# A change to a kernel

A Trainium2 kernel in Tile. Each change is traced through the code before it is run; then its result is given, and at the end why.

## The inputs

From the reference program:

~~~python
D_MODEL = 1024
BATCH = 1
SEQ = 2048
DEPTH = 1
PLE_DIM = 256
MLA_HEADS = 4
QK_NOPE_DIM = 128
QK_ROPE_DIM = 64
QK_HEAD_DIM = QK_NOPE_DIM + QK_ROPE_DIM
V_HEAD_DIM = 128
Q_LORA_RANK = 256
KV_LORA_RANK = 128
ROPE_THETA = 10000.0
MLA_WIDTH = MLA_HEADS * V_HEAD_DIM
Q_BLOCK = 128
MLSTM_HEADS = 4
MLSTM_HEAD_DIM = 128
MLSTM_WIDTH = MLSTM_HEADS * MLSTM_HEAD_DIM
CONV_WIDTH = 4
CHUNK = 64
D_MIX = MLA_WIDTH + MLSTM_WIDTH
IN_SIZES = (Q_LORA_RANK, KV_LORA_RANK, QK_ROPE_DIM, MLSTM_WIDTH, MLSTM_WIDTH, MLSTM_WIDTH, MLSTM_WIDTH, MLSTM_HEADS, MLSTM_HEADS)
D_IN = sum(IN_SIZES)
D_FF = ((8 * D_MODEL + 3 * 256 - 1) // (3 * 256)) * 256
EPS = 1e-6
kernel_name = "hymba_mla_mlstm_layer"
_drawn_inputs = setup_inputs
def setup_inputs(seed: int = 0) -> dict:
    key = jax.random.key(seed)
    ks = jax.random.split(key, 26)
    f32 = jnp.float32
    def nrm(k, shape, scale):
        return jax.random.normal(k, shape, f32) * scale
    def gain(k, shape):
        return 1.0 + 0.05 * jax.random.normal(k, shape, f32)
    L = DEPTH
    x = nrm(ks[0], (BATCH, SEQ, D_MODEL), 1.0)
    p = nrm(ks[1], (DEPTH, BATCH, SEQ, PLE_DIM), 1.0)
    offset = jax.random.randint(ks[2], (BATCH, 1), 0, 1024, dtype=jnp.int32)
    positions = (offset + jnp.arange(SEQ, dtype=jnp.int32)[None, :]).astype(jnp.int32)
    return {
        "x": x,
        "p": p,
        "positions": positions,
        "attn_pre_norm": gain(ks[3], (L, D_MODEL)),
        "attn_post_norm": gain(ks[4], (L, D_MODEL)),
        "w_in": nrm(ks[5], (L, D_MODEL, D_IN), D_MODEL ** -0.5),
        "q_norm": gain(ks[6], (L, Q_LORA_RANK)),
        "kv_norm": gain(ks[7], (L, KV_LORA_RANK)),
        "w_uq": nrm(ks[8], (L, Q_LORA_RANK, MLA_HEADS * QK_HEAD_DIM), Q_LORA_RANK ** -0.5),
        "w_ukv": nrm(ks[9], (L, KV_LORA_RANK, MLA_HEADS * (QK_NOPE_DIM + V_HEAD_DIM)), KV_LORA_RANK ** -0.5),
        "conv_w": nrm(ks[10], (L, CONV_WIDTH, 2 * MLSTM_WIDTH), CONV_WIDTH ** -0.5),
        "conv_b": nrm(ks[11], (L, 2 * MLSTM_WIDTH), 0.02),
        "gate_bias_i": nrm(ks[12], (L, MLSTM_HEADS), 0.1),
        "gate_bias_f": 3.0 + nrm(ks[13], (L, MLSTM_HEADS), 0.5),
        "mlstm_norm": gain(ks[14], (L, MLSTM_WIDTH)),
        "w_out": nrm(ks[15], (L, D_MIX, D_MODEL), D_MIX ** -0.5),
        "ffn_pre_norm": gain(ks[16], (L, D_MODEL)),
        "ffn_post_norm": gain(ks[17], (L, D_MODEL)),
        "w_gate": nrm(ks[18], (L, D_MODEL, D_FF), D_MODEL ** -0.5),
        "w_up": nrm(ks[19], (L, D_MODEL, D_FF), D_MODEL ** -0.5),
        "w_down": nrm(ks[20], (L, D_FF, D_MODEL), D_FF ** -0.5),
        "w_ple_proj": nrm(ks[21], (L, PLE_DIM, D_MODEL), PLE_DIM ** -0.5),
        "w_ple_gate": nrm(ks[22], (L, D_MODEL, D_MODEL), D_MODEL ** -0.5),
    }
def setup_inputs(seed=0):
    import zlib
    import numpy as np
    out = dict(_drawn_inputs(seed))
    spreads = {}
    factors = {'q_norm': 7.204,
     'kv_norm': 4.168,
     'conv_b': 28.607,
     'gate_bias_i': 200.0,
     'gate_bias_f': 30.832,
     'mlstm_norm': 8.0}
    for name, (base, spread) in spreads.items():
        noise = np.random.default_rng([zlib.crc32(name.encode()), seed]).standard_normal(out[name].shape)
        drawn = base * np.exp(spread * noise) if base else spread * noise
        out[name] = __import__('jax').numpy.asarray(drawn.astype(out[name].dtype))
    for name, factor in factors.items():
        out[name] = (out[name] * factor).astype(out[name].dtype)
    return out
~~~

## The kernel

This version passes the check below. Parts that the changes do not touch are left out, as marked.

~~~python
import math
from contextlib import ExitStack
import concourse.bass as bass
import concourse.tile as tile
from concourse import mybir
F32 = mybir.dt.float32
F32R = mybir.dt.float32r
I32 = mybir.dt.int32
AF = mybir.ActivationFunctionType
ALU = mybir.AluOpType
AX = mybir.AxisListType
PSUM = bass.MemoryType.PSUM
DRAM = bass.MemoryType.DRAM
P = 128
D = 1024
T = 2048
TB = 512
NB = T // TB
KD = D // P
DFF = 2816
KF = DFF // P
PLE = 256
H = 4
EPS = 1e-6
QK_SCALE = 192.0 ** -0.5
DH_SCALE = 128.0 ** -0.5
NEG = -1e30
MAGIC_RSQRT = float(0x5F3759DF)
MAGIC_ROUND = 12582912.0
def two_pi_parts():
    import numpy as np
    from fractions import Fraction
    pi = Fraction("3.14159265358979323846264338327950288419716939937510582097494459")
    rest, parts = 2 * pi, []
    for _ in range(6):
        e = math.floor(math.log2(float(rest)))
        step = Fraction(2) ** (e - 10)
        part = (rest // step) * step
        parts.append(float(part))
        rest -= part
    return parts
class Layer:
    def __init__(self, ctx, tc, a):
        self.ctx, self.tc, self.nc, self.a = ctx, tc, tc.nc, a
        self.later, self.soon, self.side = [], [], []
    def pool(self, stack, name, bufs=1, space=None):
        kw = {} if space is None else {"space": space}
        return stack.enter_context(self.tc.tile_pool(name=name, bufs=bufs, reuse_waits="tile", **kw))
    def setup(self):
# ... lines 50 to 52 left out
        def const(name, shape):
            t = c.tile(shape, F32, name=name)
            nc.scalar.dma_start(out=t, in_=a[name])
            return t
# ... lines 57 to 60 left out
        self.ones = c.tile([P, P], F32, name="ones")
        nc.vector.memset(self.ones, 1.0)
        R = H * T // P
        self.cols = c.tile([P, 3, R], F32, name="g_cols")
        self.dec = c.tile([P, R], F32, name="g_dec")
        self.rmean = {}
        for n in (1024, 256, 128):
            self.rmean[n] = c.tile([P, 1], F32, name=f"rmean{n}")
# ... lines 69 to 86 left out
        self.h2 = [dt([KD, P, TB], F32, name=f"h2_{b}") for b in range(NB)]
    def tt(self, eng, out, x, y, op):
        (self.nc.gpsimd if eng == "pool" else self.nc.vector).tensor_tensor(out=out, in0=x, in1=y, op=op)
    def split(self, src, hi, lo, hi_eng="act", lo_eng="dve"):
        if hi_eng == "act":
            self.nc.scalar.copy(out=hi, in_=src)
        else:
            self.nc.vector.tensor_copy(out=hi, in_=src)
        self.tt(lo_eng, lo, src, hi.bitcast(F32), ALU.subtract)
    def mm3(self, out, w, x, start, stop):
        mm = self.nc.tensor.matmul
        mm(out, w[0], x[0], start=start, stop=False)
        mm(out, w[0], x[1], start=False, stop=False)
        mm(out, w[1], x[0], start=False, stop=stop)
    def rsqrt(self, pool, name, m, shape):
        v = self.nc.vector
        y = pool.tile(shape, F32, name=name + "_y", bufs=2)
        b = pool.tile(shape, F32, name=name + "_b", bufs=2)
        v.tensor_scalar(y.bitcast(I32), m.bitcast(I32), -0.5, MAGIC_RSQRT, ALU.mult, ALU.add)
        for _ in range(3):
            v.tensor_tensor(b, y, y, ALU.mult)
            v.scalar_tensor_tensor(b, b, -0.5, m, ALU.mult, ALU.mult)
            v.scalar_tensor_tensor(y, b, 1.5, y, ALU.add, ALU.mult)
        return y
    def rms_begin(self, pool, acc, n, name="nrm"):
        nc = self.nc
        st = self.aux()
        for j in range(4):
            nc.tensor.matmul(st[:, j:j + 1], acc[:, j * P:(j + 1) * P], self.rmean[n], start=True, stop=True)
        m = pool.tile([P, 4], F32, name=name + "_m", bufs=2)
        nc.vector.tensor_scalar(m, st[:, 0:4], EPS, None, ALU.add)
        return self.rsqrt(pool, name, m, [P, 4])
    def rms_diag(self, pool, y):
        dg = pool.tile([P, TB], F32, name="ct", bufs=self.ct_bufs).rearrange("p (a b) -> p a b", a=4)
        self.nc.vector.tensor_tensor(dg, self.ident.unsqueeze(1).broadcast_to([P, 4, P]),
                                     y.unsqueeze(2).broadcast_to([P, 4, P]), ALU.mult)
        return dg
    def rms_end(self, pool, y, dg=None):
        nc = self.nc
        if dg is None:
            dg = self.rms_diag(pool, y)
        rb = self.aux()
        nc.tensor.matmul(rb, self.ones, dg.rearrange("p a b -> p (a b)"), start=True, stop=True)
        r = pool.tile([P, TB], F32, name="nrm_r", bufs=2)
        nc.scalar.copy(out=r, in_=rb)
        return r
    def defer(self, f, hooks=1):
        self.later.append([hooks, f])
    def rms_later(self, acc, n, then, hooks=1):
        def begin():
            y = self.rms_begin(self.g, acc, n)
            dg = self.rms_diag(self.g, y)
            self.soon.append(lambda: then(self.rms_end(self.g, y, dg)))
        self.defer(begin, hooks)
    def run_later(self):
        due = []
        for x in self.later:
            x[0] -= 1
            if x[0] <= 0:
                due.append(x)
        self.later = [x for x in self.later if x[0] > 0]
        for _, f in due:
            f()
    def run_soon(self):
        todo, self.soon = self.soon, []
        for f in todo:
            f()
    def last(self, engine):
        engine = getattr(mybir.EngineType, engine)
        return next(i for i in reversed(self.nc.cur_bb.bb.instructions) if i.engine == engine)
    def after(self, engine):
        return self.tc.issue_after(self.last(engine))
    def behind(self):
        return self.after("PE")
    def tick(self):
        if self.side:
            self.side.pop(0)()
    def bank(self):
        return self.ps.tile([P, TB], F32, name="ps")
    def aux(self):
        return self.psx.tile([P, TB], F32, name="psx")
    def square_sum(self, acc, src, first, eng="pool", tag="sq"):
        nc, g = self.nc, self.g
        if first:
            nc.scalar.activation(out=acc, in_=src, func=AF.Square)
            return
        sq = g.tile([P, TB], F32, name=tag, bufs=self.sq_bufs if tag == "sq" else 2)
        nc.scalar.activation(out=sq, in_=src, func=AF.Square)
        self.tt(eng, acc, acc, sq, ALU.add)
    def acc_tile(self):
        return self.g.tile([P, TB], F32, name="acc", bufs=self.acc_bufs)
    def load(self, src, alt=False):
        name, n = ("ct", self.ct_bufs) if alt else ("ld", self.ld_bufs)
        t = self.g.tile([P, TB], F32, name=name, bufs=n)
        self.nc.sync.dma_start(out=t, in_=src)
        return t
    def x_pair(self, src, lo_eng="dve"):
        g = self.g
        hi = g.tile([P, TB], F32R, name="xh", bufs=28)
        lo = g.tile([P, TB], F32R, name="xl", bufs=28)
        self.split(src, hi, lo, "act", lo_eng)
        return hi, lo
    def w_pair(self, src, n=TB, lo_eng="dve"):
        g = self.g
        hi = g.tile([P, TB], F32R, name="wh", bufs=self.w_bufs)
        lo = g.tile([P, TB], F32R, name="wl", bufs=self.w_bufs)
        self.split(src[:, :n], hi[:, :n], lo[:, :n], "act", lo_eng)
        return hi, lo
    def w_load(self, src, n=TB):
        t = self.g.tile([P, TB], F32, name="wr", bufs=self.wr_bufs)
        self.nc.sync.dma_start(out=t[:, :n], in_=src)
        return t
    def x_ops(self, get):
        g, tt = self.g, self.tt
        ops = [[] for _ in range(7)]
        def group(kk):
            b11, b12 = get(kk, 0), get(kk, 1)
            b21, b22 = get(4 + kk, 0), get(4 + kk, 1)
            t1 = g.tile([P, TB], F32, name="tt", bufs=2)
            t2 = g.tile([P, TB], F32, name="tt", bufs=2)
# ... lines 207 to 222 left out
    def w_ops(self, w1, w2):
        g, tt = self.g, self.tt
        a11, a12 = self.w_load(w1[:, 0:512]), self.w_load(w1[:, 512:1024])
        a21, a22 = self.w_load(w2[:, 0:512]), self.w_load(w2[:, 512:1024])
        def tmp():
            return g.tile([P, TB], F32, name="st", bufs=2)
# ... lines 229 to 241 left out
    def strassen(self, xo, pairs, emit, place=None):
        nc, g, tt = self.nc, self.g, self.tt
        def ct():
            return g.tile([P, TB], F32, name="ct", bufs=self.ct_bufs)
        def prod(ps, w, x, kk, start, stop):
            s = slice(kk * P, (kk + 1) * P)
            self.mm3(ps, (w[0][:, s], w[1][:, s]), x[kk], start, stop)
        n = len(pairs)
        for j, (w1, w2) in enumerate(pairs):
            wo = self.w_ops(w1, w2)
            ps = [self.bank() for _ in range(7)]
            if j in (0, n - 1):
                for kk in range(4):
                    for i in range(7):
                        prod(ps[i], wo[i], xo[i], kk, kk == 0, kk == 3)
                        if i in (1, 3, 5):
                            with self.behind():
                                self.tick()
                    with self.behind():
                        if kk == 2:
                            self.run_soon()
                        if kk == 1:
                            self.run_later()
            else:
                for i in range(7):
                    for kk in range(4):
                        prod(ps[i], wo[i], xo[i], kk, kk == 0, kk == 3)
                    with self.behind():
                        self.tick()
                        if i in (1, 5):
                            self.run_soon()
                        if i == 3:
                            self.run_later()
            with self.behind():
                self.run_soon()
                self.run_later()
            p1, p6, p2, p7, p5, p4, p3 = ps
            c1, u2, c2, u3, c5, c22 = (ct() for _ in range(6))
            nc.scalar.copy(out=c1, in_=p1)
            tt("dve", u2, p6, c1, ALU.add)
            nc.scalar.copy(out=c2, in_=p2)
            tt("dve", u3, p7, u2, ALU.add)
            nc.scalar.copy(out=c5, in_=p5)
            for n, t, x, y, op, eng, own in ((0, 0, c2, c1, ALU.add, "pool", c1), (1, 1, p5, u3, ALU.add, "dve", c22),
                                             (1, 0, u3, p4, ALU.subtract, "dve", u3), (0, 1, p3, u2, ALU.add, "dve", u2)):
                if n == 0 and t == 1:
                    tt("pool", u2, c5, u2, ALU.add)
                out = place and place(j, n, t)
                if out is None:
                    out = own
                tt(eng, out, x, y, op)
                emit(j, n, t, out)
    def phase1(self):
        nc, a, V = self.nc, self.a, self.vecs
        st = ExitStack()
        with st:
# ... lines 298 to 304 left out
            x0, rs = self.lead()
            def ops(get):
                def unit(k, t):
                    x = get(k, t)
                    nc.vector.scalar_tensor_tensor(x, x, V[:, k:k + 1], rs[t], ALU.mult, ALU.mult)
                    return x
                return self.x_ops(unit)
            def next_x(k, t, alt=False):
                return self.load(a["xT"][k, :, (2 + t) * TB:(3 + t) * TB], alt)
            ys = {}
            def next_stats():
                for t in range(2):
                    acc = self.acc_tile()
                    for k in range(KD):
                        self.square_sum(acc, next_x(k, t), k == 0, "pool" if k % 2 else "dve")
                        yield
                    self.defer(lambda t=t, acc=acc: ys.__setitem__(t, self.rms_begin(g, acc, 1024, "ys")))
            xo = ops(lambda k, t: x0[k, t])
            last = self.last("DVE")
            rest, self.side = self.side, []
            def behind(f):
                with self.tc.issue_after(last):
                    f()
            self.side = [lambda f=f: behind(f) for f in rest]
            halo = self.project(0, xo, None, next_stats())
            while 1 not in ys:
                self.run_soon()
                self.run_later()
            lat = self.query_latents(0)
            rs = [self.rms_end(g, ys[t]) for t in range(2)]
            self.queries(0, lat)
            xo = ops(lambda k, t: next_x(k, t, k % 2))
            self.project(1, xo, halo, None)
            self.queries(1, self.query_latents(1))
    def lead(self):
        nc, a, g, V = self.nc, self.a, self.g, self.vecs
        w, n = {}, 4
        def weight(i, o):
            raw = self.w_load(a["w_in"][i][:, o * 512:(o + 1) * 512])
            if (i, o) == (3, 1):
                hi, lo = (g.tile([P, TB], F32R, name="ct", bufs=self.ct_bufs) for _ in range(2))
                self.split(raw, hi, lo, "act", "pool")
                return hi, lo
            return self.w_pair(raw, lo_eng="pool" if i % 2 else "dve")
        def tl(name, dt=F32):
            return g.tile([P, TB], dt, name=name, bufs=self.ld_bufs if name == "ld" else 28)
        pair = [(tl("xh", F32R), tl("xl", F32R)) for _ in range(KD)]
        rs, x0 = {}, {}
        for name, at in (("ld", (0, 4, 10, 14, 17)), ("xh", (1, 3, 11, 13, 2, 7)), ("xl", (5, 15, 12, 6, 16))):
            for i in at:
                x0[i % 10, i // 10] = tl(name)
        ps, acc, y = {}, {}, {}
        def arrive(t, k):
            x = x0[k, t]
            nc.sync.dma_start(out=x, in_=a["xT"][k, :, t * TB:(t + 1) * TB])
            if k == 0:
                acc[t] = g.tile([P, TB], F32, name="ct", bufs=self.ct_bufs)
            self.square_sum(acc[t], x, k == 0, "dve" if t else "pool", "cv")
        def begin(t):
            y[t] = self.rms_begin(g, acc[t], 1024)
            y[t] = y[t], self.rms_diag(g, y[t])
        def end(t):
            rs[t] = self.rms_end(g, *y[t])
        def finish(t):
            for i in (2, 3, 0, 1):
                c = g.tile([P, TB], F32, name="ct", bufs=self.ct_bufs)
                nc.vector.tensor_tensor(c, ps[t][i], rs[t], ALU.mult)
                self.latent(0, i, t, c)
        todo = {(1, 1): lambda: (end(0), finish(0)), (1, 3): lambda: begin(1), (1, 5): lambda: end(1)}
        for t in range(2):
            ps[t] = [self.bank() for _ in range(n)]
            if t:
                for k in range(KD):
                    arrive(t, k)
                begin(0)
            for k in range(KD):
                if not t:
                    arrive(t, k)
                x = x0[k, t]
# ... lines 384 to 386 left out
                for i in range(n):
                    if t == 0 and k % 4 == 0:
                        w[i, k // 4] = weight(i, k // 4)
                    s = slice(k % 4 * P, (k % 4 + 1) * P)
                    wi = w[i, k // 4]
                    self.mm3(ps[t][i], (wi[0][:, s], wi[1][:, s]), (hi, lo), k == 0, k == KD - 1)
                todo.get((t, k), lambda: None)()
                if t == 0 and k > 0 and len(self.side) > 3:
                    self.tick()
        finish(1)
        return x0, rs
    def latent(self, tb, i, t, c):
# ... lines 399 to 404 left out
        kind = "kv" if i == 2 else "q"
        first = (b, kind) not in self.acc_l
        if first:
            self.acc_l[b, kind] = self.acc_tile() if b != 1 else g.tile([P, TB], F32, name="cv", bufs=2)
        acc = self.acc_l[b, kind]
        self.square_sum(acc, c, first)
        if i == 2 or not first:
            def begin():
                self.y_l[b, kind] = self.rms_begin(self.g, acc, 128 if i == 2 else 256, "y" + kind)
            self.defer(begin)
    def put(self, ps, dst, shape=None):
        c = self.g.tile([P, TB], F32, name="ct", bufs=self.ct_bufs)
        self.nc.scalar.copy(out=c, in_=ps)
        self.nc.sync.dma_start(out=dst, in_=c if shape is None else c.rearrange("p (j d) -> p j d", j=shape))
    def keys_values(self, tb):
        nc, a, g, V = self.nc, self.a, self.g, self.vecs
        st = {}
        def normalise(t):
            b = 2 * tb + t
            hi, lo = st[t] = [g.tile([P, TB + 3], F32R, name="raw", bufs=4)[:, :TB] for _ in range(2)]
            x = self.load(self.lat_raw[b][2])
            r = self.rms_end(g, self.y_l[b, "kv"], st["d", t])
            nc.vector.scalar_tensor_tensor(x, x, V[:, 10:11], r, ALU.mult, ALU.mult)
            self.split(x, hi, lo)
        def diag(t):
            st["d", t] = self.rms_diag(g, self.y_l[2 * tb + t, "kv"])
        def weight(c0):
            raw = g.tile([P, TB], F32, name="ld", bufs=self.ld_bufs)
            nc.sync.dma_start(out=raw[:, :256], in_=a["w_ukv"][:, c0:c0 + 256])
            t = g.tile([P, TB], F32R, name="cv", bufs=2)
            hi, lo = t[:, :256], t[:, 256:]
            self.split(raw[:, :256], hi, lo)
            st["w", c0] = hi, lo
        def k_step(hh, i, t):
            w = st["w", hh * 256]
            s = slice(i * P, (i + 1) * P)
            ps = self.aux()
            self.mm3(ps, (w[0][:, s], w[1][:, s]), st[t], True, True)
            self.put(ps, self.k_n[2 * tb + t][2 * hh + i])
        def v_step(hh, t, jj):
            w = st["w", 512 + hh * 256]
            ps = self.aux()
            for j in range(2):
                s = slice((2 * jj + j) * P, (2 * jj + j + 1) * P)
                self.mm3(ps[:, j * 256:(j + 1) * 256], (st[t][0][:, s], st[t][1][:, s]), w, True, True)
            dst = self.v_n[2 * tb + t][2 * jj:2 * jj + 2, :, hh * 256:(hh + 1) * 256]
            self.put(ps, dst.rearrange("j p d -> p j d"), 2)
        steps = [lambda: (diag(0), diag(1), weight(0)), lambda: normalise(0), lambda: (normalise(1), weight(512))]
        for hh in range(2):
            for c0 in (hh * 256, 512 + hh * 256):
                for x in range(2):
                    for y in range(2):
                        f = k_step if c0 < 512 else v_step
                        after = {256: 768}.get(c0) if (x, y) == (0, 0) else {0: 256}.get(c0) if (x, y) == (1, 1) else None
                        steps.append(lambda f=f, hh=hh, x=x, y=y, w=after: (f(hh, x, y), w and weight(w)))
        return steps
    def query_latents(self, tb):
        nc, g, V = self.nc, self.g, self.vecs
        lat = []
        for t in range(2):
# ... lines 465 to 467 left out
            for i in range(2):
# ... lines 469 to 472 left out
                else:
                    tags = ("tt", "st") if t else ("cv", "acc")
                    hi, lo = (g.tile([P, TB], F32R, name=tag, bufs=2) for tag in tags)
                    self.split(x, hi, lo, "act", "pool")
                    lat[t].append((hi, lo))
        return lat
    def queries(self, tb, lat):
        nc, a, g = self.nc, self.a, self.g
        for i0 in (2, 0, 1):
            w = self.w_pair(self.w_load(a["w_uq"][:, i0 * 512:(i0 + 1) * 512]), lo_eng="pool")
            for t in range(2):
                b = 2 * tb + t
# ... lines 485 to 495 left out
                if i0 == 2:
                    cs, sn = self.angles(b)
                    for z, (x, y, op) in enumerate(((0, 1, ALU.subtract), (1, 0, ALU.add))):
                        t1 = g.tile([P, TB], F32, name="ct", bufs=self.ct_bufs)
                        t2 = g.tile([P, TB], F32, name="ct", bufs=self.ct_bufs)
# ... lines 501 to 505 left out
    def angles(self, b):
        out = []
        for z in range(2):
            t = self.g.tile([P, TB], F32, name="ld", bufs=self.ld_bufs)
            for j in range(4):
                self.nc.sync.dma_start(out=t[32 * j:32 * j + 32, :], in_=self.cs[z, 32 * b:32 * b + 32, :])
            out.append(t)
        return out
    def rope_key(self, b, cs, sn):
        nc = self.nc
        tok = slice(b * TB, (b + 1) * TB)
        kc, ks = (self.g.tile([P, TB], F32, name="ld", bufs=self.ld_bufs) for _ in range(2))
        nc.sync.dma_start(out=kc[0:64], in_=self.kg[0:64, tok])
        nc.sync.dma_start(out=ks[0:32], in_=self.kg[32:64, tok])
        nc.sync.dma_start(out=ks[32:64], in_=self.kg[0:32, tok])
        nc.vector.tensor_tensor(kc[0:64], kc[0:64], cs[0:64], ALU.mult)
        nc.gpsimd.tensor_tensor(ks[0:64], ks[0:64], sn[0:64], ALU.mult)
        nc.vector.tensor_tensor(kc[0:32], kc[0:32], ks[0:32], ALU.subtract)
        nc.vector.tensor_tensor(kc[32:64], kc[32:64], ks[32:64], ALU.add)
        nc.sync.dma_start(out=self.k_r[b], in_=kc[0:64])
    def project(self, tb, xo, halo, stats):
        nc, a, g, V = self.nc, self.a, self.g, self.vecs
        T2 = 2 * TB
        new_halo = g.tile([P, 8, 3], F32, name="halo", bufs=3)
        raws, begun, inner = {}, set(), g.tile([P, 8, 3], F32, name="halo", bufs=3)
        order = [(12, 13)] + [(4 + 2 * i, 5 + 2 * i) for i in range(4)] + [(14, 15), (16, 17), (18, 19)]
        if tb == 1:
            order = [(2, 3), (0, 1)] + order
        def place(j, n, t):
            i = order[j][n] - 4
            if 0 <= i < 8:
                raws[i, t] = g.tile([P, TB + 3], F32, name="raw", bufs=4)
                return raws[i, t][:, 3:]
        def conv(i, t):
            raw = raws.pop((i, t))
            if t or tb:
                nc.gpsimd.tensor_copy(out=raw[:, 0:3], in_=(inner if t else halo)[:, i, :])
            else:
                nc.gpsimd.memset(raw[:, 0:3], 0.0)
            cw = self.convp[:, 5 * i:5 * i + 5]
            cv = g.tile([P, TB], F32, name="cv", bufs=2)
            nc.scalar.activation(out=cv, in_=raw[:, 0:TB], func=AF.Identity, scale=cw[:, 0:1], bias=cw[:, 4:5])
            for k in range(1, 4):
                nc.vector.scalar_tensor_tensor(cv, raw[:, k:k + TB], cw[:, k:k + 1], cv, ALU.mult, ALU.add)
            nc.scalar.activation(out=cv, in_=cv, func=AF.Silu)
            nc.sync.dma_start(out=self.qk[tb][i, :, t * TB:(t + 1) * TB], in_=cv)
        def emit(j, n, t, c):
            i = order[j][n]
            at = i, t
            b = 2 * tb + t
            if tb == 1 and at == (4, 0):
                self.gates()
            if stats is not None and (n, t) != (0, 1):
                next(stats, None)
            if i < 4:
                self.latent(tb, i, t, c)
            elif i < 12:
                i -= 4
                nc.gpsimd.tensor_copy(out=(new_halo if t else inner)[:, i, :], in_=raws[i, t][:, TB:TB + 3])
                if t == 0 or i in begun:
                    conv(i, t)
                if t == 0:
                    begun.add(i)
                    if (i, 1) in raws:
                        conv(i, 1)
                if at == (10, 1):
                    self.side += 5 * [lambda: None] + self.keys_values(tb)
            elif i < 16:
                nc.sync.dma_start(out=self.vT[tb][i - 12, :, t * TB:(t + 1) * TB], in_=c)
            else:
                h = i - 16
                nc.scalar.activation(out=c, in_=c, func=AF.Sigmoid)
                nc.gpsimd.tensor_tensor(c, c, V[:, 11 + h:12 + h].broadcast_to([P, TB]), ALU.mult)
                nc.sync.dma_start(out=self.so[tb][h, :, t * TB:(t + 1) * TB], in_=c)
        w = a["w_in"]
        self.strassen(xo, [(w[p], w[q]) for p, q in order], emit, place)
        while self.side:
            self.tick()
        return new_halo
    def rope_steps(self):
        nc, a, g = self.nc, self.a, self.g
        v, stt, ts, tt = nc.vector, nc.vector.scalar_tensor_tensor, nc.vector.tensor_scalar, nc.vector.tensor_tensor
        c2 = two_pi_parts()
        f = math.factorial
        m = {}
        self.cs = self.dram.tile([2, P, TB], F32, name="cs")
        def load():
            ropec = m["ropec"] = g.tile([P, 1], F32, name="ropec")
            nc.scalar.dma_start(out=ropec, in_=a["ropec"])
            r, k, kl, kh = (g.tile([P, TB + 3], F32, name="raw", bufs=4)[:, :TB] for _ in range(4))
            pos = k.bitcast(I32)
            for b in range(NB):
                nc.scalar.dma_start(out=pos[32 * b:32 * b + 32, :],
                                    in_=a["positions"][b * TB:(b + 1) * TB].partition_broadcast(32))
            v.tensor_copy(out=r, in_=pos)
            ts(r, r, ropec[:, 0:1], None, ALU.mult)
            m["t"] = r, k, kl, kh
        def turns():
            r, k, kl, kh = m["t"]
            ts(k, r, 1.0 / (2.0 * math.pi), MAGIC_ROUND, ALU.mult, ALU.add)
            ts(k, k, MAGIC_ROUND, None, ALU.subtract)
            v.tensor_copy(out=kh.bitcast(F32R), in_=k)
            tt(kl, k, kh, ALU.subtract)
        def reduce(parts):
            r, k, kl, kh = m["t"]
            for c in parts:
                stt(r, kh, -c, r, ALU.mult, ALU.add)
                stt(r, kl, -c, r, ALU.mult, ALU.add)
        def square():
            h, co, s, z = m["t"]
            ts(h, h, 0.5, None, ALU.mult)
            tt(z, h, h, ALU.mult)
            ts(s, z, 1.0 / f(13), None, ALU.mult)
            ts(co, z, 1.0 / f(12), None, ALU.mult)
        def series(w, coefs):
            h, co, s, z = m["t"]
            x = co if w else s
            for d, sg in coefs:
                stt(x, x, sg / f(d), z, ALU.add, ALU.mult)
        def last():
            h, co, s, z = m["t"]
            stt(s, s, 1.0, h, ALU.add, ALU.mult)
            ts(co, co, 1.0, None, ALU.add)
            stt(h, s, 2.0, co, ALU.mult, ALU.mult)
            stt(z, s, -2.0, s, ALU.mult, ALU.mult)
            ts(z, z, 1.0, None, ALU.add)
            nc.scalar.dma_start(out=self.cs[0], in_=z)
            nc.scalar.dma_start(out=self.cs[1], in_=h)
        return [load, turns, lambda: reduce(c2[:3]), lambda: reduce(c2[3:]), turns, lambda: reduce(c2[:4]), square,
                lambda: series(0, ((11, -1), (9, 1), (7, -1), (5, 1), (3, -1))),
                lambda: series(1, ((10, -1), (8, 1), (6, -1), (4, 1), (2, -1))), last]
    def phase2(self):
        nc, a = self.nc, self.a
        st = ExitStack()
        with st:
# ... lines 641 to 645 left out
            self.Cst = mp.tile([P, H, 130], F32, name="Cst", bufs=2)
            nc.vector.memset(self.Cst, 0.0)
            self.mask2 = mp.tile([P, P], F32, name="mask2")
            nc.sync.dma_start(out=self.mask2, in_=a["mask_sl"])
            self.vaug = []
            for i in range(3):
                t = mp.tile([P, H, 130], F32, name=f"vaug{i}")
# ... lines 653 to 655 left out
    def gates(self):
        nc, a, gp = self.nc, self.a, self.g
        v, act = nc.vector, nc.scalar.activation
        NC = T // P
        R = H * NC
        def g(name, shape=(R, P)):
            return gp.tile(list(shape), F32, name="g_" + name, bufs=1)
        rows = []
        for _ in range(2):
            x = gp.tile([P, 4, P], F32, name="ct", bufs=self.ct_bufs)
# ... lines 666 to 668 left out
        self.rd = self.dram.tile([2, R, P], F32, name="g_rd")
# ... lines 670 to 684 left out
        ag = self.dram.tile([2, R], F32, name="g_ag")
# ... lines 686 to 697 left out
        md = self.dram.tile([3, R], F32, name="g_md")
# ... lines 699 to 718 left out
    def mlstm(self, gi):
        nc, mp = self.nc, self.mp
        v, mm = nc.vector, nc.tensor.matmul
        NC = T // P
        half, o2 = divmod(gi * 256, 2 * TB)
        b, off = divmod(gi * 256, TB)
        def bank():
            return self.psM.tile([P, TB], F32, name="ps_m")
        qk = mp.tile([P, 8, 256], F32, name="qk", bufs=2)
        nc.sync.dma_start(out=qk, in_=self.qk[half].rearrange("i p t -> p i t")[:, :, o2:o2 + 256])
        so = mp.tile([P, H, 256], F32, name="so", bufs=1)
        nc.sync.dma_start(out=so, in_=self.so[half].rearrange("h p t -> p h t")[:, :, o2:o2 + 256])
        vt = mp.tile([P, H, 256], F32, name="vt", bufs=1)
        nc.sync.dma_start(out=vt, in_=self.vT[half].rearrange("h p t -> p h t")[:, :, o2:o2 + 256])
        hb = mp.tile([P, 2, H, P], F32, name="hb", bufs=1)
        ss = mp.tile([P, 8], F32, name="ss", bufs=2)
        for cc in range(2):
# ... lines 736 to 740 left out
            for h in range(H):
                nc.tensor.transpose(v_ps[:, h * P:(h + 1) * P], vt[:, h, cs], self.ident)
            nc.scalar.copy(out=va[:, :, 0:128], in_=v_ps.rearrange("p (h d) -> p h d", d=P))
            mxb = mp.tile([P, H, P], F32, name="mxb", bufs=2)
            inb = mp.tile([P, H, P], F32, name="inb", bufs=2)
# ... lines 746 to 759 left out
            kw = mp.tile([P, H, P], F32, name="kw", bufs=1)
            v.tensor_tensor(kw, k_ps.rearrange("p (h l) -> p h l", l=P), cols[1].broadcast_to([P, H, P]), ALU.mult)
            Cn = mp.tile([P, H, 130], F32, name="Cst", bufs=2)
            dn = mp.tile([P, H], F32, name="dn", bufs=2)
# ... lines 764 to 784 left out
            for h in range(H):
                sq = mp.tile([P, P], F32, name="hsq", bufs=2)
                nc.scalar.activation(out=sq, in_=hb[:, cc, h], func=AF.Square, accum_out=ss[:, 4 * cc + h:4 * cc + h + 1])
            self.Cst = Cn
        m = mp.tile([P, 8], F32, name="hm", bufs=2)
# ... lines 790 to 793 left out
        o = mp.tile([P, H, 256], F32, name="mo", bufs=1)
# ... lines 795 to 801 left out
    def attention(self, st):
        nc, a = self.nc, self.a
        ap = self.ap = self.pool(st, "attn")
        self.identr = ap.tile([P, P], F32R, name="identr")
        nc.vector.tensor_copy(out=self.identr, in_=self.ident)
        mraw = ap.tile([P, 384], F32, name="mraw")
        nc.sync.dma_start(out=mraw, in_=a["mask_qk"])
        self.mask = ap.tile([P, 384], F32R, name="mask")
        nc.vector.tensor_copy(out=self.mask, in_=mraw)
        self.pz = []
        for s in range(2):
            t = ap.tile([P, 2, 256], F32R, name=f"pz{s}")
# ... lines 814 to 816 left out
        for h in range(H):
            self.kn, self.vn = [], []
            for qb in range(NB):
                self.kn.append(self.fetch(self.k_n[qb][h], "kn", 6))
                self.vn.append(self.fetch(self.v_n[qb][:, :, h * P:(h + 1) * P].rearrange("t p d -> p t d"), "vn", 6))
                if h == 0:
                    raw = ap.tile([P, TB], F32, name="araw", bufs=3)
                    for z in range(2):
                        nc.sync.dma_start(out=raw[64 * z:64 * z + 64], in_=self.k_r[qb])
                    hi, lo = (ap.tile([P, TB], F32R, name=f"kr{s}_{qb}") for s in range(2))
# ... lines 827 to 831 left out
    def fetch(self, src, name, bufs):
        ap = self.ap
        raw = ap.tile([P, TB], F32, name="araw", bufs=3)
        if len(src.shape) == 3:
            self.nc.sync.dma_start(out=raw.rearrange("p (t d) -> p t d", d=P), in_=src)
        else:
            self.nc.sync.dma_start(out=raw, in_=src)
        hi = ap.tile([P, TB], F32R, name=name + "h", bufs=bufs)
        lo = ap.tile([P, TB], F32R, name=name + "l", bufs=bufs)
        self.split(raw, hi, lo, "act", "pool")
        return hi, lo
    def attend(self, h, qb):
# ... lines 844 to 847 left out
        raw = ap.tile([P, TB], F32, name="araw", bufs=3)
        for z in range(4):
            nc.sync.dma_start(out=raw[32 * z:32 * z + 32], in_=self.q_r[qb][z % 2, 32 * h:32 * h + 32])
        qr = ap.tile([P, TB], F32R, name="qr", bufs=2)
        nc.scalar.copy(out=qr, in_=raw)
        nc.gpsimd.tensor_tensor(qr[64:128], raw[64:128], qr[64:128].bitcast(F32), ALU.subtract)
        nch = qb + 1
        mx = ap.tile([P, 4, nch], F32, name=f"mx{nch}", bufs=2)
        sm = ap.tile([P, 4, nch], F32, name=f"sm{nch}", bufs=2)
        pt = {}
        for j in range(4):
            qs = slice(j * P, (j + 1) * P)
            for c in range(nch):
# ... lines 861 to 863 left out
                s_ps = self.psS.tile([P, TB], F32, name="ps_s")
# ... lines 865 to 868 left out
                mm(o, qr[:, qs], kr[c][0][:, :n], start=False, stop=False)
                mm(o, qr[:, qs], kr[c][1][:, :n], start=False, stop=not diag)
                if diag:
                    if j == 0:
# ... lines 873 to 876 left out
                p = pt[j, c] = ap.tile([P, TB], F32, name="p", bufs=22)
                nc.scalar.activation(out=p[:, :w], in_=s_ps[:, :w], func=AF.Exp,
                                     bias=mx[:, j, c:c + 1], accum_out=sm[:, j, c:c + 1])
        fac = ap.tile([P, 4, nch], F32, name=f"fac{nch}", bufs=2)
        if nch == 1:
            v.reciprocal(fac, sm)
        else:
            rs = ap.tile([P, 4], F32, name="rs", bufs=2)
            mn = ap.tile([P, 4], F32, name="mn", bufs=2)
# ... lines 886 to 900 left out
        o_ps = self.psO.tile([P, TB], F32, name="ps_o")
        nkt = 4 * qb + 4
        for kt in range(nkt):
            j0 = max(0, kt - 4 * qb)
            t_ps = self.psT.tile([P, TB], F32, name="ps_t")
# ... lines 906 to 912 left out
            else:
                th = ap.tile([P, TB], F32R, name="pth", bufs=3)
                tl = ap.tile([P, TB], F32R, name="ptl", bufs=3)
                ph, pl = th[:, c0:], tl[:, c0:]
                a0, b0 = c0, 0
            nc.scalar.copy(out=ph[:, b0:], in_=t_ps[:, c0:])
            v.tensor_tensor(pl[:, b0:], t_ps[:, c0:], ph[:, b0:].bitcast(F32), ALU.subtract)
            vk = (vn[kt // 4][0][:, kc], vn[kt // 4][1][:, kc])
            self.mm3(o_ps[:, a0:], vk, (ph, pl), kt == 0, kt == nkt - 1)
        o = ap.tile([P, TB], F32, name="ao", bufs=2)
        nc.scalar.copy(out=o, in_=o_ps)
        nc.sync.dma_start(out=self.mix[qb][h], in_=o)
    def phase3(self):
        nc, a, V = self.nc, self.a, self.vecs
        st = ExitStack()
        with st:
            g = self.g = self.pool(st, "ffn")
            self.ps = self.pool(st, "ps", bufs=7, space=PSUM)
            self.psx = self.pool(st, "psx", bufs=1, space=PSUM)
            self.ld_bufs, self.w_bufs, self.ct_bufs = 5, 7, 7
            self.wr_bufs, self.acc_bufs, self.sq_bufs = 5, 4, 1
            rf, f_done = {}, []
            self.h2_done = 0
            def linear(xo, w, nt, tb, dst, accs, copy_eng="act"):
                for t in range(2):
                    accs[2 * tb + t] = self.acc_tile()
                seen = set()
                def emit(j, n, t, c):
                    b = 2 * tb + t
                    nc.sync.dma_start(out=dst[b][2 * j + n], in_=c)
                    self.square_sum(accs[b], c, b not in seen)
                    seen.add(b)
                self.strassen(xo, [(w[2 * j], w[2 * j + 1]) for j in range(nt // 2)], emit)
            acc1 = {}
            def first_norm(b, r):
                acc = self.acc_tile()
                for n in range(KD):
                    y = self.load(self.y1[b][n])
                    x = self.load(a["xT"][n, :, b * TB:(b + 1) * TB])
                    nc.vector.scalar_tensor_tensor(y, y, V[:, 16 + n:17 + n], r, ALU.mult, ALU.mult)
                    nc.gpsimd.tensor_tensor(y, y, x, ALU.add)
                    nc.sync.dma_start(out=self.h1[b][n], in_=y)
                    self.square_sum(acc, y, n == 0, "dve")
                if b < 2:
                    self.defer(lambda: rf.__setitem__(b, self.rms_begin(g, acc, 1024, f"rf{b}")), 4)
                else:
                    self.rms_later(acc, 1024, lambda r: make_f(b, r), 6)
            def make_f(b, r):
                for n in range(KD):
                    x = self.load(self.h1[b][n])
                    nc.vector.scalar_tensor_tensor(x, x, V[:, 24 + n:25 + n], r, ALU.mult, ALU.mult)
                    nc.sync.dma_start(out=self.f[b][n], in_=x)
                f_done.append(b)
            for tb in range(2):
                xo = self.x_ops(lambda k, t: self.load(self.mix[2 * tb + t][k], k % 2))
                linear(xo, a["w_out"], KD, tb, self.y1, acc1)
                for b in (2 * tb, 2 * tb + 1):
                    self.rms_later(acc1[b], 1024, lambda r, b=b: first_norm(b, r))
            for tb in range(2):
                def get(k, t):
                    b = 2 * tb + t
                    x = self.load(self.h1[b][k], k % 2)
                    nc.vector.scalar_tensor_tensor(x, x, V[:, 24 + k:25 + k], r[t], ALU.mult, ALU.mult)
                    return x
                if tb == 0:
                    while 1 not in rf:
                        self.run_soon()
                        self.run_later()
                    r = [self.rms_end(g, rf[t]) for t in range(2)]
                    self.gate_up(0, self.x_ops(get))
                else:
                    while 3 not in f_done:
                        self.run_soon()
                        self.run_later()
                    self.gate_up(1, self.x_ops(lambda k, t: self.load(self.f[2 + t][k], k % 2)))
            for b in range(NB):
                xs = [self.x_pair(self.load(self.hf[b][k]), "pool" if k % 3 == 0 else "dve") for k in range(KF)]
                acc = self.acc_tile()
                for n in range(KD):
                    ps = self.bank()
                    for k0 in range(0, KF, 4):
                        kn = min(4, KF - k0)
                        w = self.w_load(a["w_down"][n][:, k0 * P:(k0 + kn) * P], kn * P)
                        w = self.w_pair(w, kn * P, "pool" if k0 % 8 else "dve")
                        for k in range(kn):
                            s = slice(k * P, (k + 1) * P)
# ... lines 999 to 1003 left out
                    y = g.tile([P, TB], F32, name="ct", bufs=self.ct_bufs)
                    nc.vector.tensor_copy(out=y, in_=ps)
                    nc.sync.dma_start(out=self.y2[b][n], in_=y)
                    self.square_sum(acc, y, n == 0)
                self.rms_later(acc, 1024, lambda r, b=b: self.second_norm(b, r))
            for tb in range(2):
                while self.h2_done < 2 * tb + 2:
                    self.run_soon()
                    self.run_later()
                self.embed(tb, self.x_ops(lambda k, t: self.load(self.h2[2 * tb + t][k], k % 2)))
    def second_norm(self, b, r):
        nc, V = self.nc, self.vecs
        for n in range(KD):
            y, h = self.load(self.y2[b][n]), self.load(self.h1[b][n])
            nc.vector.scalar_tensor_tensor(y, y, V[:, 32 + n:33 + n], r, ALU.mult, ALU.mult)
            nc.gpsimd.tensor_tensor(y, y, h, ALU.add)
            nc.sync.dma_start(out=self.h2[b][n], in_=y)
        self.h2_done = b + 1
    def gate_up(self, tb, xo):
        nc, a, g = self.nc, self.a, self.g
        sil, up = {}, {}
        def emit(j, n, t, c):
            if n == 0:
                nc.scalar.activation(out=c, in_=c, func=AF.Silu)
                sil[t] = c
            else:
                up[t] = c
            if t in sil and t in up:
                s = sil.pop(t)
                self.tt("pool" if t else "dve", s, up.pop(t), s, ALU.mult)
                nc.sync.dma_start(out=self.hf[2 * tb + t][j], in_=s)
        self.strassen(xo, [(a["w_gate"][j], a["w_up"][j]) for j in range(KF)], emit)
    def embed(self, tb, xo):
        nc, a, g = self.nc, self.a, self.g
        pp = []
        for t in range(2):
            for k in range(2):
                x = self.load(a["pT"][k, :, (2 * tb + t) * TB:(2 * tb + t + 1) * TB])
                hi = g.tile([P, TB], F32R, name="acc", bufs=self.acc_bufs)
                lo = g.tile([P, TB], F32R, name="ppl", bufs=4)
                self.split(x, hi, lo, "act", "pool")
                pp.append((hi, lo))
        wp = {}
        def emit(j, n, t, c):
            i = 2 * j + n
            b = 2 * tb + t
            if j not in wp:
                wp.clear()
                wp[j] = self.w_pair(self.w_load(a["w_ple_proj"][:, j * 512:(j + 1) * 512]))
            w = wp[j]
            ps = self.aux()
            for k in range(2):
                s = slice((2 * n + k) * P, (2 * n + k + 1) * P)
                self.mm3(ps, (w[0][:, s], w[1][:, s]), pp[2 * t + k], k == 0, k == 1)
            nc.scalar.activation(out=c, in_=c, func=AF.Sigmoid)
            nc.vector.tensor_tensor(c, ps, c, ALU.mult)
            if i < 4 and t == 1:
                nc.vector.tensor_tensor(c, c, self.load(self.h2[b][i]), ALU.add)
            else:
                hi, lo = xo[0][i] if i < 4 else xo[6 if t else 2][i - 4]
                nc.vector.tensor_tensor(c, c, hi.bitcast(F32), ALU.add)
                nc.gpsimd.tensor_tensor(c, c, lo.bitcast(F32), ALU.add)
            nc.sync.dma_start(out=a["outT"][i, :, b * TB:(b + 1) * TB], in_=c)
        w = a["w_ple_gate"]
        self.strassen(xo, [(w[2 * j], w[2 * j + 1]) for j in range(KD // 2)], emit)
def layer(tc, a, phases=3):
    with ExitStack() as ctx:
        k = Layer(ctx, tc, a)
        k.setup()
        for i in range(1, phases + 1):
            getattr(k, f"phase{i}")()
        return k
def layout(inp):
    import numpy as np
    n = {k: np.asarray(v) for k, v in inp.items()}
    f = lambda x: np.ascontiguousarray(x)
    c128 = lambda v: v.reshape(-1, P).T
    def tiles(w):
        K, N = w.shape
        return w.reshape(K // P, P, N // P, P).transpose(2, 1, 0, 3).reshape(N // P, P, K)
    a = {}
    a["xT"] = f(n["x"][0].T.reshape(KD, P, T))
    a["pT"] = f(n["p"][0, 0].T.reshape(2, P, T))
    a["positions"] = f(n["positions"][0].astype(np.int32))
# ... lines 1088 to 1091 left out
    mq, mk, mv, mo = (w[:, 448 + 512 * i:960 + 512 * i] for i in range(4))
    a["w_in"] = f(tiles(np.concatenate([w[:, 0:384], kg, mq, mk, mv, mo], axis=1)))
    wq = n["w_uq"][0].reshape(256, H, 192)
    cols = [wq[:, h, 0:128] for h in range(H)]
    cols += [wq[:, :, 128:160].reshape(256, P), wq[:, :, 160:192].reshape(256, P)]
    a["w_uq"] = f(tiles(np.concatenate(cols, axis=1)).transpose(1, 0, 2).reshape(P, 1536))
    wkv = n["w_ukv"][0].reshape(P, H, 256)
    a["w_ukv"] = f(np.concatenate([wkv[:, :, 0:128].reshape(P, 512), wkv[:, :, 128:].reshape(P, 512)], axis=1))
    a["w_out"] = f(tiles(n["w_out"][0]))
    a["w_gate"] = f(tiles(n["w_gate"][0]))
    a["w_up"] = f(tiles(n["w_up"][0]))
    a["w_down"] = f(tiles(n["w_down"][0]))
    a["w_ple_gate"] = f(tiles(n["w_ple_gate"][0]))
    a["w_ple_proj"] = f(tiles(n["w_ple_proj"][0]).transpose(1, 0, 2).reshape(P, 2048))
    vecs = np.zeros((P, 48), np.float32)
    for o, nm in ((0, "attn_pre_norm"), (8, "q_norm"), (10, "kv_norm"), (11, "mlstm_norm"),
# ... lines 1108 to 1115 left out
    a["ropec"] = f(np.tile(inv, 4)[:, None])
# ... lines 1117 to 1122 left out
def kernel(**inputs):
# ... lines 1124 to 1129 left out
    for name, v in arrays.items():
        aps[name] = nc.dram_tensor(name, v.shape, mybir.dt.from_np(v.dtype), kind="ExternalInput").ap()
    aps["outT"] = nc.dram_tensor("outT", (KD, P, T), F32, kind="ExternalOutput").ap()
# ... lines 1133 to 1138 left out
~~~

## The check

Each version is built for the chip and then run in the instruction-level simulator with its race detector on. The run must end, and the outputs must be finite and agree with the reference within bounds. A version can fail by a data race, a semaphore race, a deadlock, NaN or inf, wrong values, a read of memory that it has not written, or a refusal by the build. The simulator fills memory that was never written with NaN and refuses most reads of bytes that still belong to an earlier tile. Tile gives a tile its slot at its first write; tiles of one tag take their slots in the order in which the code first writes them, while other ready work may be reordered; a deadlock over slots is found when the kernel is built. The race detector takes semaphore waits and drains, with what follows from them, as order. Queue order serves between TensorE's matmuls and transposes, except in the row-tile case below; on another engine it does not order a compute instruction's write after an earlier compute instruction's read, whatever the distance. It also counts as data races, when nothing orders them, two engines on one PSUM bank and 32-partition quadrant, reads included; two matmuls from different row tiles of one tiling mode into one bank and quadrant; and two Pool instructions in which different Q7 cores both read or both write the same 16 partitions, the cores being counted from each operand's start partition. A wait on an engine's compute instruction covers its earlier compute instructions. Most reads of SBUF or PSUM bytes last written under another tensor's name are refused, padding included.

## Change 1, to the kernel above

~~~diff
--- before.py
+++ after.py
@@ -954,7 +954,7 @@
                     nc.sync.dma_start(out=self.h1[b][n], in_=y)
                     self.square_sum(acc, y, n == 0, "dve")
                 if b < 2:
-                    self.defer(lambda: rf.__setitem__(b, self.rms_begin(g, acc, 1024, f"rf{b}")), 4)
+                    self.defer(lambda: rf.__setitem__(b, self.rms_begin(g, acc, 1024, f"rf{b}")), 4 + b)
                 else:
                     self.rms_later(acc, 1024, lambda r: make_f(b, r), 6)
             def make_f(b, r):
@@ -1043,20 +1043,24 @@
                 lo = g.tile([P, TB], F32R, name="ppl", bufs=4)
                 self.split(x, hi, lo, "act", "pool")
                 pp.append((hi, lo))
-        wp = {}
-        def emit(j, n, t, c):
-            i = 2 * j + n
-            b = 2 * tb + t
-            if j not in wp:
-                wp.clear()
-                wp[j] = self.w_pair(self.w_load(a["w_ple_proj"][:, j * 512:(j + 1) * 512]))
-            w = wp[j]
+        proj = {}
+        def project(j, n, t):
+            if (n, t) == (0, 0):
+                proj["w"] = self.w_pair(self.w_load(a["w_ple_proj"][:, j * 512:(j + 1) * 512]))
+            w = proj["w"]
             ps = self.aux()
             for k in range(2):
                 s = slice((2 * n + k) * P, (2 * n + k + 1) * P)
                 self.mm3(ps, (w[0][:, s], w[1][:, s]), pp[2 * t + k], k == 0, k == 1)
+            tag = "sq" if (n, t) == (1, 0) else "tt" if (n, t) == (0, 1) else "nrm_r"
+            y = proj[j, n, t] = g.tile([P, TB], F32, name=tag, bufs=1 if tag == "sq" else 2)
+            nc.scalar.copy(out=y, in_=ps)
+        tiles = ((0, 0), (1, 1), (1, 0), (0, 1))
+        def emit(j, n, t, c):
+            i = 2 * j + n
+            b = 2 * tb + t
             nc.scalar.activation(out=c, in_=c, func=AF.Sigmoid)
-            nc.vector.tensor_tensor(c, ps, c, ALU.mult)
+            nc.vector.tensor_tensor(c, proj.pop((j, n, t)), c, ALU.mult)
             if i < 4 and t == 1:
                 nc.vector.tensor_tensor(c, c, self.load(self.h2[b][i]), ALU.add)
             else:
@@ -1064,6 +1068,9 @@
                 nc.vector.tensor_tensor(c, c, hi.bitcast(F32), ALU.add)
                 nc.gpsimd.tensor_tensor(c, c, lo.bitcast(F32), ALU.add)
             nc.sync.dma_start(out=a["outT"][i, :, b * TB:(b + 1) * TB], in_=c)
+            if (n, t) == (0, 1) and j < KD // 2 - 1:
+                self.side += [lambda n=n, t=t: project(j + 1, n, t) for n, t in tiles]
+        self.side += [lambda n=n, t=t: project(0, n, t) for n, t in tiles]
         w = a["w_ple_gate"]
         self.strassen(xo, [(w[2 * j], w[2 * j + 1]) for j in range(KD // 2)], emit)
 def layer(tc, a, phases=3):
~~~

### Trace

1. The diff, hunk by hunk.
 - `first_norm`: the hook count for `rf0` stays 4 and for `rf1` becomes 5. It touches tag `acc` (4 slots), the `psx` bank and `rf1_m/_y/_b`.
 - `embed`, first part: the matmuls of `w_ple_proj` move from `emit` into `project(j, n, t)`. It touches `wr`, `wh`, `wl`, `psx`, and adds a ScalarE copy into a tile of `sq` (1), `tt` (2) or `nrm_r` (2).
 - `emit`: the multiply reads `proj.pop((j, n, t))` in SBUF instead of `ps`.
 - `embed`, last part: four closures are put on `self.side` before `strassen`, and four more after each emit of (0, 1) with j < 3.

2. Hook count. Does `rf[1]` still appear in time, and does `acc` run out? `linear` for tb = 1 has four pairs. At j=0, kk=1, `run_later` begins acc1[0] and acc1[1]. At kk=2, `run_soon` runs `first_norm(0)` and `first_norm(1)`, which defer with 4 and 5. `run_later` then comes at the end of j=0 (3, 4), j=1 i=3 (2, 3), end of j=1 (1, 2), j=2 i=3 (0, 1) and end of j=2 (–, 0). So rf0 fires at j=2 i=3 and rf1 at the end of j=2, with j=3 still to come. The `while 1 not in rf` loop would cover a later firing as well.

3. The `acc` order is acc1[0], acc1[1], fn0, fn1, acc1[2], acc1[3]. acc1[2] and acc1[3] take the slots that the two `rms_begin` calls freed. The next `acc` tile is fn2, created only once `gate_up(0)` runs its hooks. By then fn1 has been read by rf1's `rms_begin`. The variable `b` in the lambda is the argument of `first_norm`, so nothing binds late. This hunk closes.

4. Is every `proj` key present when `emit` pops it? Inside `strassen`, `n = len(pairs)` is 4 at j=0, and the inner `for n, t, ...` leaves n = 0. So only j=0 takes the first branch and j = 1, 2, 3 take the `else`. At j=0 ticks come at i = 1, 3, 5 of each kk. The four closures run at kk=0 i=1, 3, 5 and kk=1 i=1. At j=1..3 there are seven ticks, and the four queued closures run at i = 0..3. `tiles` starts with (0, 0), so `proj["w"]` is set before use.

5. Could older entries on `self.side` delay them? Phase 1's `project` ends with `while self.side: self.tick()`, and phase 3's printed code adds none before `embed`. At j=3 nothing is queued, so `embed(1)` starts with an empty list. `phase2`, `attend` and `mlstm` are partly left out; their printed lines queue nothing.

6. Closures. In `lambda n=n, t=t: project(j + 1, n, t)` the j belongs to that call of `emit`, and n and t are defaults. j=2 queues project(3, ...), whose slice is columns 1536:2048 of 2048. `pp[2 * t + k]` and the slice of `w` keep the former indices, so the values match. The copy is fp32 into fp32 and covers all 512 columns, written by matmuls with `start` at k=0.

7. `wh`/`wl` have 7 slots, and `w_ops` gives 7 pairs. Does the eighth pair, now asked for during the products, block them? At j=0, `project(0, 0, 0)` is traced at kk=0 i=1, but its `wh` needs a slot whose last reader is a kk=3 matmul. Its matmuls get an edge after the PE instruction last traced. The later products get no edge to the projection: they write other tiles and read weights already split. They remain ready work and can go ahead. The eighth pair then gets its slot, and the projections run before the emits need them. At j≥1 the first weights are finished after one i's four kk steps. The tag order stays 7, 1, 7, 1, as it was with `w_pair` in `emit`.

8. `wr` has 5 slots: four loads for `w_ops` and the fifth for the projection. The raw tile may wait for `wh`; the next `w_ops` loads use the other four. They are needed only for wh tiles that come after the projection's in order, so no circle forms.

9. `psx` has one slot and `nrm_r` two. Block 3's second norm may run inside `embed(0)`; can it close a circle? At j=0 the projections use nrm_r A (0,0), nrm_r B (1,1), sq (1,0) and tt (0,1). After them `run_later` does `rms_begin`, and at kk=2 `run_soon` calls `rms_end`, which wants a third nrm_r tile, C. C waits for A, which is released by the multiply in `emit(0, 0, 0)`. That multiply needs c1 and c2 in `ct`, the products and A. It needs no `psx`, since `emit` no longer calls `aux`, and no `ld` because t = 0. So A is freed, C is written and the `psx` bank is freed.

10. `ct` has 7 slots: one diagonal `dg` plus c1, u2, c2, u3, c5, c22 make 7. `dg` is released by the matmul of `rms_end`, which does not wait for C. If block 2's norm were pending too (the middle lines of the down loop are left out), there would be two diagonals. Then c22 waits for the first, whose matmul also waits for nothing in `emit`. The second nrm_r tile would wait for B, freed by the multiply of `emit(0, 1, 1)` before that emit's load.

11. `ld` has 5 slots. `second_norm(3)` writes its 16 loads before the load in `emit(0, 1, 1)`. Those loads drain once C exists, and C needs only `emit(0, 0, 0)`. Project(1, 0, 0) takes B's slot after the `emit(0, 1, 1)` multiply. Project(1, 1, 1) takes C's slot after the eight multiplies of `second_norm`. Those depend on loads of y2 and h1, not on j=1. No edge points back.

12. The other borrowed tags. `sq` with bufs=1 equals `self.sq_bufs` of phase 3. `square_sum` is not called inside `embed`, and project(1, 1, 0) waits only for `emit(0, 1, 0)`. `tt` belongs to `x_ops`; the pass for tb = 1 is traced after the whole of `embed(0)`, so its tiles follow released ones. All three tags exist in the `ffn` pool with the same shape, so space does not grow.

13. Engines and banks. ScalarE reads PSUM and writes SBUF, and VectorE now multiplies two SBUF tiles that both start at partition 0. As the Trainium skill's PSUM page puts it, two engines must not be on one bank and quadrant at once. The PE write and ScalarE read of `psx` are a true dependency; the next writer waits for the release. Banks stay at 7 + 1.

14. `pp` uses `acc` (4) and `ppl` (4), held until project(3, ...). No `acc` tile is asked for inside `embed(0)`: `second_norm` sums no squares, and rms uses its own `nrm_*` tags. `embed(1)` asks only after all readers are traced.

15. Weighing: no step ended in a failure. The riskiest new access is the two `nrm_r` tiles held across the products while `rms_end` for block 3 wants a third with the only `psx` bank occupied. It is closed by `nc.vector.tensor_tensor(c, proj.pop((j, n, t)), c, ALU.mult)` in the (0, 0) emit, which needs neither that bank nor a load. What remains is slot behaviour in the left-out lines. The forecast is a pass.

Verdict before the run: it passes the check (chance of passing: 85 in 100).

### Result

The version deadlocked.

~~~text
DeadlockException: Deadlock detected!
Tile acc_24675 (needed by I-24677, InstTensorCopy from kernel.py::92) is waiting for a slot of tag 'acc' (without tag= or offset=, a tile's tag is its name) of pool 'ffn' (bufs=4); all of that tag's slots are held by acc_23535, acc_24657, acc_24663, acc_24669.
Tile ld_24872 (needed by I-24873, InstDMACopy from kernel.py::181) is waiting for a slot of tag 'ld' (without tag= or offset=, a tile's tag is its name) of pool 'ffn' (bufs=5); all of that tag's slots are held by ld_24673, ld_24858, ld_24860, ld_24865, ld_24867.
Tile ps_25015 (needed by I-25022, InstMatmult from kernel.py::98) is waiting for a slot of tag 'ps' (without tag= or offset=, a tile's tag is its name) of pool 'ps' (bufs=7); all of that tag's slots are held by ps_24721, ps_24722, ps_24723, ps_24724, ps_24725, ps_24726, ps_24727.
Tile psx_24770 (needed by I-24771, InstMatmult from kernel.py::98) is waiting for a slot of tag 'psx' (without tag= or offset=, a tile's tag is its name) of pool 'psx' (bufs=1); all of that tag's slots are held by psx_24755.
Tile wh_25011 (needed by I-25013, InstTensorCopy from kernel.py::92) is waiting for a slot of tag 'wh' (without tag= or offset=, a tile's tag is its name) of pool 'ffn' (bufs=7); all of that tag's slots are held by wh_24736, wh_24984, wh_24989, wh_24993, wh_24998, wh_25002, wh_25006.
Tile wr_25192 (needed by I-25193, InstDMACopy from kernel.py::197) is waiting for a slot of tag 'wr' (without tag= or offset=, a tile's tag is its name) of pool 'ffn' (bufs=5); all of that tag's slots are held by wr_24975, wr_25034, wr_25186, wr_25188, wr_25190.
If the tiles on a line above must be live at the same time, raise bufs= for their tag or give some of them another tag.
  line 1140, in kernel: with tile.TileContext(nc, schedule_with_timeline_sim=True) as tc:
~~~

## Trying a fix

The `acc` line names one sum, acc_23535, the last block's from the down loop, and three of the four `pp` hi tiles. The fourth, acc_24675, waits for that sum, whose reader is the deferred `rms_begin`. The `psx` line holds psx_24755: counted from ps_24727, that is `project(0, 1, 1)`, which reads `pp[3]`, the pair of acc_24675. It keeps the only bank, so psx_24770 of `project(0, 1, 0)` waits, and `rms_begin`, traced by `run_later` only at the end of kk=1, comes later still. The circle closes. The line `self.side += ... project(0, n, t)` starts these closures at kk=0. The other lines follow from it. A repair must trace `rms_begin` before them; six empty ticks do so and keep `second_norm` under the products.

~~~diff
--- before.py
+++ after.py
@@ -1071,5 +1071,5 @@
             if (n, t) == (0, 1) and j < KD // 2 - 1:
                 self.side += [lambda n=n, t=t: project(j + 1, n, t) for n, t in tiles]
-        self.side += [lambda n=n, t=t: project(0, n, t) for n, t in tiles]
+        self.side += 6 * [lambda: None] + [lambda n=n, t=t: project(0, n, t) for n, t in tiles]
         w = a["w_ple_gate"]
         self.strassen(xo, [(w[2 * j], w[2 * j + 1]) for j in range(KD // 2)], emit)
~~~

The first pair has twelve ticks. Six empty ones end before `run_later` at kk=1, so `rms_begin` takes `psx` first and frees acc_23535; ticks seven to ten run all four projections before any emit. New is that `rms_end` now sits between the third and fourth projection. Its third `nrm_r` tile waits for the multiply of `emit(0, 0, 0)`, which needs neither the bank nor the fourth projection. No space is added. A hidden circle over `nrm_r` remains the main risk. Chance of passing: 87 in 100.

The patched version passed the check.

The run confirms that the patched version builds and passes; it was not run on a chip. The patch cures the fault: `rms_begin` now asks for `psx` before any projection does. It traces the projections later than kk=0 and kk=1 of the first pair, in `embed(1)` too, where no norm is pending. Draining the deferred work before the closures are queued is another place to mend, not run. The hook count and the new tags were not tested alone. The words "must trace `rms_begin` before them" above are too strict: in the first pair only the two projections with t = 1 read `pp[3]`, so only those have to come after `rms_begin`; another slot or another tag for the hi tiles of `pp` would also open this circle, if the space allows it. Neither was run.

## Why change 1 failed

The rule is in the section on the check: a tile takes its slot at its first write, and tiles of one tag do so in code order. So a tile of the one-slot tag `psx` that waits for an input holds back every later `psx` tile, the one of `rms_begin` included.

In the passing kernel `emit` called `self.aux()` after the products, behind `rms_begin`, so the `pp` pairs could wait for block 3's sum without holding the bank.

On a chip. The build stops while the instructions are being ordered, so no program exists and nothing reaches a chip.

The trace in hindsight. Step 14 is false where it says "No `acc` tile is asked for inside `embed(0)`". The `pp` loop asks for four there, while `self.rms_later(acc, 1024, ...)` has left block 3's accumulator to a later `run_later`. One plus four exceeds four slots.

Step 4 had the deciding schedule, and step 9 placed `run_later` after the projections. Step 9 then examined `nrm_r` for `rms_end` and never asked whether `rms_begin` could get the one `psx` bank. Step 7 took the projections' inputs as ready ("the projections run before the emits need them").

The conclusion of step 9 ("So A is freed, C is written and the `psx` bank is freed") and step 11's "C needs only `emit(0, 0, 0)`" are false for the failing version: C is written from the result of `rms_end`, which needs `rms_begin` first. Step 10 is incomplete for the same reason: the diagonal's value needs `rms_begin`, so the diagonal is never written and later `ct` tiles queue behind it.

Step 15 ranked the `nrm_r` tiles as the main risk, while the message lists none. Its "It is closed by" the (0, 0) multiply, "which needs neither that bank nor a load", is false for the failing version too: c1 and c2 of that multiply queue in `ct` behind the diagonal, and the diagonal needs `rms_begin` and so the bank. For the same reason A is not freed in step 9. The patched version still holds two of them when `rms_end` asks for its own, and it passes.

To carry over. When work that writes a new tile is moved earlier in the code, list the inputs it waits for. An input of the tile's first write must not depend, through a slot or otherwise, on a later tile of the same tag. Where no other slot of the tag can come free before the tile is released, as with the one slot of `psx`, the same goes for every input needed before that release. Here `pp[3]` depended on the `psx` tile of a deferred `rms_begin`.
